# A change to a kernel

A Trainium2 kernel in Tile. Each change is traced through the code before it is run; then its result is given, and at the end why.

## The inputs

From the reference program:

~~~python
D_MODEL = 1024
BATCH = 1
SEQ = 2048
DEPTH = 1
DEC_BATCH = 8
DEC_SEQ = 4
PAST_LEN = 16384
PAGE_SIZE = 128
D_MIX = D_MODEL
D_RWKV = D_MIX // 2
D_POOL = D_MIX - D_RWKV
HEAD_SIZE = 64
N_HEADS = D_RWKV // HEAD_SIZE
D_DECAY_LORA = 64
D_AAA_LORA = 64
POOL_WINDOWS = (2, 4, 8, 16)
N_POOL_GROUPS = len(POOL_WINDOWS)
POOL_GROUP = D_POOL // N_POOL_GROUPS
POOL_BUF = max(POOL_WINDOWS) - 1
D_SHIFT = 3 * D_RWKV + D_DECAY_LORA + D_AAA_LORA
D_IN = D_SHIFT + D_RWKV + 2 * D_POOL
NORM_EPS = 1e-6
GN_EPS = 64e-5
L2_EPS = 1e-12
kernel_name = "hymba_rwkv7_pool_decode_step"
_drawn_inputs = setup_inputs
def setup_inputs(seed: int = 0) -> dict:
    key = jax.random.key(seed)
    ks = jax.random.split(key, 24)
    n = jax.random.normal
    L = DEPTH
    return {
        "x_prompt": n(ks[0], (BATCH, SEQ, D_MODEL), jnp.float32),
        "x_sample": n(ks[1], (DEC_BATCH, DEC_SEQ, D_MODEL), jnp.float32),
        "state_shift": n(ks[2], (L, DEC_BATCH, D_SHIFT), jnp.float32),
        "state_wkv": 0.3 * n(ks[3], (L, DEC_BATCH, N_HEADS, HEAD_SIZE, HEAD_SIZE), jnp.float32),
        "state_pool": n(ks[4], (L, DEC_BATCH, POOL_BUF, D_POOL), jnp.float32),
        "norm_w": 1.0 + 0.05 * n(ks[5], (L, D_MODEL), jnp.float32),
        "w_in": n(ks[6], (L, D_MODEL, D_IN), jnp.float32) * D_MODEL ** -0.5,
        "mu_shift": jax.random.uniform(ks[7], (L, D_SHIFT), jnp.float32),
        "w_decay_b": 0.1 * n(ks[8], (L, D_DECAY_LORA, D_RWKV), jnp.float32) * D_DECAY_LORA ** -0.5,
        "w0": n(ks[9], (L, D_RWKV), jnp.float32),
        "w_aaa_b": 0.5 * n(ks[10], (L, D_AAA_LORA, D_RWKV), jnp.float32) * D_AAA_LORA ** -0.5,
        "a0": 0.1 * n(ks[11], (L, D_RWKV), jnp.float32),
        "k_k": 0.85 + 0.1 * n(ks[12], (L, D_RWKV), jnp.float32),
        "k_a": 1.0 + 0.1 * n(ks[13], (L, D_RWKV), jnp.float32),
        "r_k": 0.1 * n(ks[14], (L, N_HEADS, HEAD_SIZE), jnp.float32),
        "gn_w": 1.0 + 0.05 * n(ks[15], (L, D_RWKV), jnp.float32),
        "gn_b": 0.02 * n(ks[16], (L, D_RWKV), jnp.float32),
        "pool_w": n(ks[17], (L, N_POOL_GROUPS, POOL_GROUP, POOL_GROUP), jnp.float32) * POOL_GROUP ** -0.5,
        "pool_scale": 0.5 + 0.1 * n(ks[18], (L, D_POOL), jnp.float32),
        "w_out": n(ks[19], (L, D_MIX, D_MODEL), jnp.float32) * D_MIX ** -0.5,
        "norm_f": 1.0 + 0.05 * n(ks[20], (D_MODEL,), jnp.float32),
    }
def setup_inputs(seed=0):
    import zlib
    import numpy as np
    out = dict(_drawn_inputs(seed))
    spreads = {}
    factors = {'w_decay_b': 4.87, 'gn_w': 3.021, 'gn_b': 7.329}
    for name, (base, spread) in spreads.items():
        noise = np.random.default_rng([zlib.crc32(name.encode()), seed]).standard_normal(out[name].shape)
        drawn = base * np.exp(spread * noise) if base else spread * noise
        out[name] = __import__('jax').numpy.asarray(drawn.astype(out[name].dtype))
    for name, factor in factors.items():
        out[name] = (out[name] * factor).astype(out[name].dtype)
    return out
~~~

## The kernel

This version passes the check below. Parts that the changes do not touch are left out, as marked.

~~~python
import math
from contextlib import ExitStack
import concourse.bass as bass
import concourse.tile as tile
from concourse import mybir
from concourse.masks import make_identity
from concourse._compat import with_exitstack
F32 = mybir.dt.float32
F32R = mybir.dt.float32r
I32 = mybir.dt.int32
AF = mybir.ActivationFunctionType
ALU = mybir.AluOpType
P = 128
T = 2048
D = 1024
G = 512
NG = T // G
KC = D // P
NPAIR = 4
CH = 64
NCH = G // CH
NM = 25
DECAY_C = math.exp(-0.5)
NORM_EPS = 1e-6
GN_EPS = 64e-5
L2_EPS = 1e-12
WINS = (2, 4, 8, 16)
SB, ST = 8, 4
NS = SB * ST
XB = 12
MU, NW, W0, A0, KK, KA, RK, GW, GB, PSC, NPAR = 0, 13, 21, 25, 29, 33, 37, 41, 45, 49, 53
def rsqrt_newton(nc, pool, out, v, shape, nm, iters=3):
    u = pool.tile(shape, F32, tag="nwt", name=f"nwt_{nm}", bufs=2)
    nc.vector.tensor_scalar(out=out.bitcast(I32), in0=v.bitcast(I32), scalar1=1, scalar2=None,
                            op0=ALU.logical_shift_right)
    nc.vector.tensor_scalar(out=out.bitcast(I32), in0=out.bitcast(I32), scalar1=-1, scalar2=0x5F3759DF,
                            op0=ALU.mult, op1=ALU.add)
    for _ in range(iters):
        nc.vector.tensor_tensor(out=u, in0=out, in1=out, op=ALU.mult)
        nc.vector.scalar_tensor_tensor(out=u, in0=u, scalar=-0.5, in1=v, op0=ALU.mult, op1=ALU.mult)
        nc.vector.scalar_tensor_tensor(out=out, in0=u, scalar=1.5, in1=out, op0=ALU.add, op1=ALU.mult)
@with_exitstack
def tile_trunk(ctx, tc, xT, xtok, xsT, xstok, par, w_in, wlora, pool_w, w_out, norm_f, st_shift, st_wkv, st_pool,
               y_p, y_s, nsh_p, nwkv_p, npool_p, nsh_s, nwkv_s, npool_s):
    nc = tc.nc
    V, A, PE, GP = nc.vector, nc.scalar, nc.tensor, nc.gpsimd
    mult, add, sub = ALU.mult, ALU.add, ALU.subtract
    cp = ctx.enter_context(tc.tile_pool(name="cp", bufs=1))
    sb = ctx.enter_context(tc.tile_pool(name="sb", bufs=2))
    ps = ctx.enter_context(tc.tile_pool(name="ps", bufs=1, space=bass.MemoryType.PSUM))
    dr = ctx.enter_context(tc.tile_pool(name="dr", bufs=2, space=bass.MemoryType.DRAM))
    do = ctx.enter_context(tc.tile_pool(name="do", bufs=1, space=bass.MemoryType.DRAM))
    def bank(tag, name, bufs, shape=(P, 512)):
        return ps.tile(list(shape), F32, tag=tag, name=name, bufs=bufs)
    ident = cp.tile([P, P], F32, tag="ident", name="ident")
    make_identity(nc, ident)
    ones = cp.tile([P, P], F32, tag="ones", name="ones")
    GP.memset(ones, 1.0)
    bones = cp.tile([P, P], F32, tag="bones", name="bones")
    GP.memset(bones, 0.0)
    for h in range(2):
        GP.memset(bones[64 * h:64 * h + 64, 64 * h:64 * h + 64], 1.0)
    rmask = cp.tile([P, NCH, CH], F32, tag="rmask", name="rmask")
    GP.memset(rmask, 1.0)
    GP.memset(rmask[:, :, 0:1], 0.0)
    dmask = cp.tile([P, 8, 32], F32, tag="dmask", name="dmask")
    GP.memset(dmask, 0.0)
    dm2 = dmask.rearrange("p m t -> p (m t)")
    for q in range(4):
        GP.memset(dm2[32 * q:32 * q + 32, q::36], 1.0)
    cinv = cp.tile([P, 16], F32, tag="cinv", name="cinv")
    for t in range(16):
        GP.memset(cinv[:, t:t + 1], 1.0 / (t + 1))
    pr = cp.tile([P, NPAR], F32, tag="pr", name="pr")
    nc.sync.dma_start(pr, par)
    om = cp.tile([P, 13], F32, tag="om", name="om")
    V.tensor_scalar(out=om, in0=pr[:, MU:MU + 13], scalar1=-1.0, scalar2=1.0, op0=mult, op1=add)
    h0 = cp.tile([P, 8], F32, tag="h0", name="h0")
    V.tensor_scalar(out=h0, in0=pr[:, W0:W0 + 8], scalar1=0.5, scalar2=None, op0=mult)
    nkk = cp.tile([P, 4], F32, tag="nkk", name="nkk")
    V.tensor_scalar(out=nkk, in0=pr[:, KK:KK + 4], scalar1=-0.5, scalar2=None, op0=mult)
    hka = cp.tile([P, 4], F32, tag="hka", name="hka")
    V.tensor_scalar(out=hka, in0=pr[:, KA:KA + 4], scalar1=0.5, scalar2=None, op0=mult)
    oka = cp.tile([P, 4], F32, tag="oka", name="oka")
    V.tensor_scalar(out=oka, in0=pr[:, KA:KA + 4], scalar1=-0.5, scalar2=1.0, op0=mult, op1=add)
    lw = sb.tile([P, 512], F32, tag="t1", name="lw")
    nc.sync.dma_start(lw, wlora[0])
    lwx = sb.tile([P, 512], F32, tag="t1", name="lwx")
    nc.sync.dma_start(lwx, wlora[1])
    lwh = cp.tile([P, 2, 512], F32R, tag="lwh", name="lwh")
# ... lines 91 to 94 left out
    lwl = cp.tile([P, 512], F32R, tag="lwl", name="lwl")
    V.tensor_tensor(out=lwl[0:64], in0=lw[0:64], in1=lwh[0:64, 0, :].bitcast(F32), op=sub)
    V.tensor_tensor(out=lwl[64:128], in0=lw[64:128], in1=lwh[64:128, 1, :].bitcast(F32), op=sub)
    pw = cp.tile([P, 4, P], F32, tag="pw", name="pw")
    nc.sync.dma_start(pw, pool_w)
    carry = cp.tile([P, 13], F32, tag="carry", name="carry")
    V.memset(carry, 0.0)
    pcarry = cp.tile([P, 4, 15], F32, tag="pcarry", name="pcarry")
    V.memset(pcarry, 0.0)
    sst = cp.tile([P, NPAIR, 2, CH], F32, tag="sst", name="sst")
    V.memset(sst[64:128], 0.0)
    lam2 = []
    for i in range(2):
        l = cp.tile([P, NCH, CH + 1], F32, tag=f"lam{i}", name=f"lam{i}")
        V.memset(l[:, :, 0:1], 1.0)
        lam2.append(l)
    o_d = do.tile([8, P, T], F32, tag="o_d", name="o_d")
    spr = cp.tile([P, NM, NS], F32, tag="spr", name="spr")
    def rstd_of(ss, n, k, nm):
        rs = sb.tile([P, 4], F32, tag="rs", name=f"rs_{nm}")
        sm = sb.tile([P, 4], F32, tag="sm", name=f"sm_{nm}")
        V.tensor_tensor(out=sm[:n, :k], in0=ss[:n, :k, 0], in1=ss[:n, :k, 1], op=add)
        V.tensor_scalar(out=sm[:n, :k], in0=sm[:n, :k], scalar1=1.0 / D, scalar2=NORM_EPS, op0=mult, op1=add)
        rsqrt_newton(nc, sb, rs[:n, :k], sm[:n, :k], [n, k], nm)
        return rs
    def sumsq(x, out, nm):
        j = sb.tile([P, 512], mybir.dt.bfloat16, tag="tmp", name=f"junk_{nm}", bufs=3)
        A.activation(j[:x.shape[0]], x, AF.Square, accum_out=out)
    def split_x(kc, x_kc, rb, hi, lo, nm):
        xn = sb.tile([P, 512], F32, tag="xn", name=f"xn_{nm}_{kc}")
        n = x_kc.shape[-1]
        V.scalar_tensor_tensor(out=xn[:, :n], in0=x_kc, scalar=pr[:, NW + kc:NW + kc + 1], in1=rb, op0=mult, op1=mult)
        xv = xn[:, :n]
        if len(hi.shape) == 3:
            xv = xv.rearrange("p (a b) -> p a b", a=2)
        A.activation(hi, xv, AF.Copy)
        V.tensor_tensor(out=lo, in0=xv, in1=hi.bitcast(F32), op=sub)
    def bcast_rows(rs, cols, n, nm):
        rb = bank("mm", f"rb_{nm}", 2)
        for i in range(cols):
            dg = sb.tile([P, P], F32, tag="sn", name=f"dg_{nm}_{i}")
            V.tensor_scalar(out=dg[:n, :n], in0=ident[:n, :n], scalar1=rs[:n, i:i + 1], scalar2=None, op0=mult)
            PE.matmul(rb[:, i * n:(i + 1) * n], ones[:n, :], dg[:n, :n], start=True, stop=True)
        rbs = sb.tile([P, cols * n], F32, tag=f"rbs{cols}", name=f"rbs_{nm}", bufs=1)
        A.activation(rbs, rb[:, :cols * n], AF.Copy)
        return rbs
    def stats(g, ret):
        def one(rows, n, k, nm):
            ss = sb.tile([P, 4, 2], F32, tag="ss", name=f"ss_{nm}")
            for i in range(k):
                for f in range(2):
                    t = sb.tile([P, 512], F32, tag="xr", name=f"xt_{nm}_{i}_{f}")
                    nc.sync.dma_start(t[:n], rows[i * n:(i + 1) * n, f * 512:(f + 1) * 512])
                    sumsq(t[:n], ss[:n, i, f:f + 1], f"{nm}_{i}_{f}")
                    yield
            rs = rstd_of(ss, n, k, nm)
            yield
            yield
            return bcast_rows(rs, k, n, nm)
        ret["rb"] = yield from one(xtok[g * G:(g + 1) * G, :], P, 4, f"g{g}")
        if g == NG - 1:
            yield
            ret["rbs"] = yield from one(xstok, NS, 1, "s")
            ret["sxr"] = sb.tile([P, KC, NS], F32, tag="sxr", name="sxr", bufs=1)
            nc.sync.dma_start(ret["sxr"], xsT)
    def prep_x(g, st, xs, kcs):
        last = g == NG - 1
        n = G + NS if last else G
        for kc in kcs:
            xr = sb.tile([P, 512], F32, tag="xr", name=f"xr_{g}_{kc}")
            nc.sync.dma_start(xr, xT[kc, :, g * G:(g + 1) * G])
            hi = sb.tile([P, n], F32R, tag="xh", name=f"xh_{g}_{kc}", bufs=XB)
            lo = sb.tile([P, n], F32R, tag="xl", name=f"xl_{g}_{kc}", bufs=XB)
            halves = lambda t: t.rearrange("p (a b) -> p a b", a=2)
            tok = (lambda t: halves(t)[:, :, 0:256]) if last else (lambda t: t)
            split_x(kc, xr, st["rb"], tok(hi), tok(lo), f"g{g}")
            if last:
                split_x(kc, st["sxr"][:, kc, :], st["rbs"], halves(hi)[:, :, 256:272], halves(lo)[:, :, 256:272], "s")
            xs.append((hi, lo))
            yield
    def proj(g, m, xs):
        raw = sb.tile([P, KC, P], F32, tag="wr", name=f"wr_{g}_{m}")
        nc.sync.dma_start(raw, w_in[m])
        hi = sb.tile([P, KC, P], F32R, tag="wh", name=f"wh_{g}_{m}")
        lo = sb.tile([P, KC, P], F32R, tag="wl", name=f"wl_{g}_{m}")
        A.activation(hi, raw, AF.Copy)
        V.tensor_tensor(out=lo, in0=raw, in1=hi.bitcast(F32), op=sub)
        last = g == NG - 1
        segs = []
        w = 272 if last else 512
        for s in range(2 if last else 1):
            pp = bank("pp", f"pp_{g}_{m}_{s}", 2)
            c = slice(s * w, (s + 1) * w)
            for kc in range(KC):
                xh, xl = xs[kc]
                PE.matmul(pp[:, :w], hi[:, kc, :], xh[:, c], start=(kc == 0), stop=False)
                PE.matmul(pp[:, :w], hi[:, kc, :], xl[:, c], start=False, stop=False)
                PE.matmul(pp[:, :w], lo[:, kc, :], xh[:, c], start=False, stop=(kc == KC - 1))
                if kc % (4 if last else 2) == (3 if last else 1):
                    yield
            if last:
                A.activation(spr[:, m, 16 * s:16 * s + 16], pp[:, 256:272], AF.Copy)
                segs.append((pp, 256 * s, 256))
            else:
                segs.append((pp, 0, G))
        return segs
    def shift(g, m, segs, tag, bufs=2):
        t1 = sb.tile([P, 512], F32, tag="t1", name=f"t1_{g}_{m}")
        o = sb.tile([P, 512], F32, tag=tag, name=f"{tag}_{g}_{m}", bufs=bufs)
        mu = pr[:, MU + m:MU + m + 1]
        for pp, a, n in segs:
            e = a + n
            A.activation(t1[:, a:e], pp[:, :n], AF.Identity, scale=om[:, m:m + 1])
            V.scalar_tensor_tensor(out=o[:, a + 1:e], in0=pp[:, 0:n - 1], scalar=mu, in1=t1[:, a + 1:e],
                                   op0=mult, op1=add)
            V.scalar_tensor_tensor(out=o[:, a:a + 1], in0=carry[:, m:m + 1], scalar=mu, in1=t1[:, a:a + 1],
                                   op0=mult, op1=add)
            V.tensor_copy(carry[:, m:m + 1], pp[:, n - 1:n])
        return o
    def lora_in(g, pp):
        xs = shift(g, 12, pp, "tmp", 3)
        sw = sb.tile([P, 512], F32R, tag="sw", name=f"sw_{g}", bufs=1)
        sa = sb.tile([P, 512], F32R, tag="sa", name=f"sa_{g}", bufs=1)
        th = sb.tile([P, 512], F32, tag="t1", name=f"lth_{g}")
        A.activation(th[0:64], xs[0:64], AF.Tanh)
        A.activation(sw[0:64], th[0:64], AF.Copy)
        V.tensor_tensor(out=sw[64:128], in0=th[0:64], in1=sw[0:64].bitcast(F32), op=sub)
        A.activation(sa[64:128], xs[64:128], AF.Copy)
        V.tensor_tensor(out=sa[0:64], in0=xs[64:128], in1=sa[64:128].bitcast(F32), op=sub)
        return sw, sa
    def lora_out(g, j, w, st):
        z = bank("mm", f"z_{g}_{j}_{w}", 2)
        c = slice(j * P, (j + 1) * P)
        PE.matmul(z, lwh[:, w, c], st, start=True, stop=False)
        r = slice(64 * w, 64 * w + 64)
        PE.matmul(z, lwl[r, c], st[r], start=False, stop=True)
        t = sb.tile([P, 512], F32, tag=f"th{w}", name=f"th{w}_{g}_{j}", bufs=1)
        A.activation(t, z, AF.Tanh, scale=0.5, bias=h0[:, 4 * w + j:4 * w + j + 1])
        return t
    def gate(g, m, segs, tag):
        t1 = sb.tile([P, 512], F32, tag="t1", name=f"gt_{g}_{m}")
        sg = sb.tile([P, 512], F32, tag=tag, name=f"{tag}_{g}_{m}", bufs=2 if tag == "sg" else 1)
        for pp, a, n in segs:
            A.activation(t1[:, a:a + n], pp[:, :n], AF.Tanh, scale=0.5)
            V.scalar_tensor_tensor(out=sg[:, a:a + n], in0=t1[:, a:a + n], scalar=1.0, in1=pp[:, :n], op0=add, op1=mult)
        return sg
    def c3(ap):
        return ap.rearrange("p (c t) -> p c t", t=CH)
    alive = [0]
    lanes = {"prod": [], "solve": [], "chain": [], "x": [], "tail": []}
    def step(lane, n=1):
        q = lanes[lane]
        for _ in range(n):
            if not q:
                return
            try:
                next(q[0])
            except StopIteration:
                q.pop(0)
    def drain(lane):
        while lanes[lane]:
            step(lane)
    def run(gen):
        for i, _ in enumerate(gen):
            step("prod")
            step("solve")
            step("chain", 2)
            step("x")
            step("tail")
    def pair_front(g, j, xs, lst, u):
        nm = f"{g}_{j}"
        sw, sa = lst
        ths = lora_out(g, j, 0, sw)
        tha = lora_out(g, j, 1, sa)
        V.tensor_scalar(out=ths, in0=ths, scalar1=0.5, scalar2=0.5, op0=mult, op1=add)
        cs = sb.tile([P, 512], F32, tag="cs", name=f"cs_{nm}", bufs=1)
        V.tensor_tensor_scan(out=cs, data0=rmask.rearrange("p c t -> p (c t)"), data1=ths, initial=0.0,
                             op0=mult, op1=add)
        lam = lam2[(g * NPAIR + j) % 2]
        A.activation(lam[:, :, 1:], c3(cs), AF.Exp, scale=-DECAY_C)
        A.activation(cs, cs, AF.Exp, scale=DECAY_C)
        lc = sb.tile([P, 2, NCH], F32, tag="lc", name=f"lc_{nm}", bufs=3)
        for h in range(2):
            A.activation(lc[64:128, h, :], lam[64 * h:64 * h + 64, :, CH], AF.Copy)
        u["lc"] = lc
        k = shift(g, 4 + j, (yield from proj(g, 4 + j, xs)), "kps", 1)
        while alive[0] >= 2:
            for l in ("prod", "solve", "chain"):
                step(l)
        alive[0] += 1
        AR = sb.tile([P, 2, NCH, P], F32, tag="AR", name=f"AR_{nm}")
        BK = sb.tile([P, 2, NCH, P], F32, tag="BK", name=f"BK_{nm}", bufs=1)
        kk2 = sb.tile([P, 512], F32, tag="tmp", name=f"kk2_{nm}", bufs=3)
        A.activation(kk2, k, AF.Square, scale=pr[:, KK + j:KK + j + 1])
        V.scalar_tensor_tensor(out=AR[:, 1, :, 0:64], in0=c3(k), scalar=pr[:, KK + j:KK + j + 1],
                               in1=lam[:, :, 0:CH], op0=mult, op1=mult)
        V.tensor_tensor(out=cs, in0=k, in1=cs, op=mult)
        ab = sb.tile([P, 512], F32, tag="tmp", name=f"ab_{nm}", bufs=3)
        A.activation(ab, tha, AF.Identity, scale=nkk[:, j:j + 1], bias=nkk[:, j:j + 1])
        V.tensor_tensor(out=BK[:, 1, :, 64:128], in0=c3(cs), in1=c3(ab), op=mult)
        A.activation(tha, tha, AF.Identity, scale=hka[:, j:j + 1], bias=oka[:, j:j + 1])
        V.tensor_tensor(out=BK[:, 1, :, 0:64], in0=c3(cs), in1=c3(tha), op=mult)
        nc.sync.dma_start(BK[64:128, 0], BK[0:64, 1])
        sq = bank("mm", f"sq_{nm}", 2)
        PE.matmul(sq, bones, kk2, start=True, stop=True)
        sqs = sb.tile([P, 512], F32, tag="tmp", name=f"sqs_{nm}", bufs=3)
        A.activation(sqs, sq, AF.Copy)
        dS = dr.tile([2, 2, NCH, 32], F32, tag="dS", name=f"dS_{nm}")
        for h in range(2):
            for b in range(2):
                nc.sync.dma_start(dS[b, h:h + 1],
                                    sqs[64 * h:64 * h + 1].rearrange("p (c b t) -> p b c t", b=2, t=32)[:, b])
        r = shift(g, j, (yield from proj(g, j, xs)), "rps", 1)
        V.tensor_tensor(out=AR[:, 1, :, 64:128], in0=c3(r), in1=lam[:, :, 1:], op=mult)
        nc.sync.dma_start(AR[64:128, 0], AR[0:64, 1])
        prod = sb.tile([P, 512], F32, tag="tmp", name=f"prod_{nm}", bufs=3)
        V.scalar_tensor_tensor(out=c3(prod), in0=AR[:, 1, :, 64:128], scalar=pr[:, RK + j:RK + j + 1],
                               in1=BK[:, 1, :, 0:64], op0=mult, op1=mult)
        u.update(AR=AR, BK=BK, dS=dS)
        lanes["prod"].append(products(g, j, u))
        v = shift(g, 8 + j, (yield from proj(g, 8 + j, xs)), "vps", 2)
        u["v"] = v
        bo = bank("mm", f"bo_{nm}", 2)
        PE.matmul(bo, bones, prod, start=True, stop=True)
        bv = sb.tile([P, 512], F32, tag="bv", name=f"bv_{nm}")
        V.tensor_tensor(out=bv, in0=bo, in1=v, op=mult)
        u["bv"] = bv
        u["sg"] = gate(g, 13 + j, (yield from proj(g, 13 + j, xs)), "sg")
    def products(g, j, u):
        nm = f"{g}_{j}"
        AR, BK = u["AR"], u["BK"]
        for _ in range(2):
            yield
        HT = sb.tile([P, 2, NCH, 64], F32, tag="HT", name=f"HT_{nm}")
        BKt = sb.tile([P, 2, NCH, 64], F32, tag="BKt", name=f"BKt_{nm}")
        for c2 in range(NCH // 2):
            pa = bank("pa", f"pa_{nm}_{c2}", 1, (P, 2, 2, P))
            for h in range(2):
                for c in range(2):
                    cc = 2 * c2 + c
                    PE.matmul(pa[:, h, c, :], BK[64:128, h, cc, :], AR[64:128, h, cc, :], start=True, stop=True)
            cr = slice(2 * c2, 2 * c2 + 2)
            A.activation(HT[0:64, :, cr, :], pa[64:128, :, :, 0:64], AF.Copy)
            A.activation(HT[64:128, :, cr, :], pa[64:128, :, :, 64:128], AF.Copy)
            A.activation(AR[0:64, :, cr, :], pa[0:64], AF.Copy)
            yield
        v = AR[0:64].rearrange("p h c (s t) -> p (h c) s t", s=2)
        GP.affine_select(out=v, in_=v, pattern=[[0, 2 * NCH], [1, 2], [1, 64]], compare_op=ALU.is_ge, fill=0.0,
                         base=-1, channel_multiplier=-1)
        v = HT[64:128].rearrange("p h c t -> p (h c) t")
        GP.affine_select(out=v, in_=v, pattern=[[0, 2 * NCH], [1, 64]], compare_op=ALU.is_ge, fill=0.0,
                         base=0, channel_multiplier=-1)
        for h in range(2):
            tr = bank("tr", f"trb_{nm}_{h}", 1, (P, NCH, 64))
            for c in range(NCH):
                PE.transpose(tr[:, c, :], BK[64:128, h, c, :], ident[64:128, 64:128])
            A.activation(BKt[:, h], tr, AF.Copy)
            yield
        u.update(HT=HT, BKt=BKt)
        lanes["solve"].append(solve(g, j, u))
    def solve(g, j, u):
        nm = f"{g}_{j}"
        HT, dS = u["HT"], u["dS"]
        dA = dr.tile([2, 16, 32, 32], F32, tag="dA", name=f"dA_{nm}")
        TT = HT.rearrange("i h c t -> i (h c) t")
        for b in range(2):
            nc.sync.dma_start(dA[b].rearrange("p i t -> i p t"), TT[32 * b:32 * b + 32, :, 32 * b:32 * b + 32])
        L = sb.tile([P, 32, 32], F32, tag="L", name=f"L_{nm}", bufs=1)
        a2 = sb.tile([P, 32], F32, tag="a2", name=f"a2_{nm}")
        for q in range(4):
            nc.sync.dma_start(a2[32 * q:32 * q + 32], dS.rearrange("b h c t -> (b h c) t"))
            nc.sync.dma_start(L[32 * q:32 * q + 32], dA.rearrange("b p i t -> (b p) i t"))
        for _ in range(3):
            yield
        V.tensor_scalar(out=a2, in0=a2, scalar1=L2_EPS, scalar2=None, op0=add)
        V.reciprocal(a2, a2)
        V.tensor_tensor(out=L, in0=L, in1=a2.unsqueeze(1).broadcast_to([P, 32, 32]), op=mult)
        X = sb.tile([P, 8, 32], F32, tag="X", name=f"X_{nm}", bufs=1)
        V.tensor_tensor(out=X, in0=dmask, in1=a2.unsqueeze(1).broadcast_to([P, 8, 32]), op=mult)
        for i in range(31):
            n, w = i // 4 + 1, 31 - i
            tm = sb.tile([P, 80], F32, tag="Xt", name=f"Xt_{nm}_{i}")
            tm = tm[:, :n * w].rearrange("p (n w) -> p n w", w=w)
            V.tensor_tensor(out=tm, in0=X[:, :n, i:i + 1].broadcast_to([P, n, w]),
                            in1=L[:, i:i + 1, i + 1:].broadcast_to([P, n, w]), op=mult)
            V.tensor_tensor(out=X[:, :n, i + 1:], in0=X[:, :n, i + 1:], in1=tm, op=add)
            if i % 4 == 3:
                yield
        dX = dr.tile([2, 16, 8, 4, 32], F32, tag="dX", name=f"dX_{nm}")
        for q in range(4):
            nc.sync.dma_start(dX.rearrange("b p m q t -> q (b p) m t")[q], X[32 * q:32 * q + 32])
        GP.memset(TT[32:64, :, 0:32], 0.0)
        for b in range(2):
            nc.sync.dma_start(TT[32 * b:32 * b + 32, :, 32 * b:32 * b + 32],
                                dX[b].rearrange("p m q t -> (m q) p t"))
        for _ in range(3):
            yield
        T11 = sb.tile([32, 16, 32], F32, tag="tmp", name=f"T11_{nm}", bufs=3)
        V.transpose(T11, TT[0:32, :, 0:32])
        yield
        q1 = bank("mm", f"q1_{nm}", 2, (P, 16, 32))
        for p in range(16):
            PE.matmul(q1[32:64, p, :], TT[0:32, p, 32:64], T11[:, p, :], start=True, stop=True)
        qs = sb.tile([64, 16, 32], F32, tag="tmp", name=f"qs_{nm}", bufs=3)
        A.activation(qs[32:64], q1[32:64], AF.Copy)
        yield
        q2 = bank("mm", f"q2_{nm}", 2, (P, 16, 32))
        for p in range(16):
            PE.matmul(q2[0:32, p, :], qs[32:64, p, :], TT[32:64, p, 32:64], start=True, stop=True)
        A.activation(TT[0:32, :, 32:64], q2[0:32], AF.Copy)
        lanes["chain"].append(pair_chain(g, j, u))
    def pair_chain(g, j, u):
        nm = f"{g}_{j}"
        AR, HT, BKt, lc, v = u["AR"], u["HT"], u["BKt"], u["lc"], u["v"]
        Y = bank("py", f"Y_{nm}", 1, (P, NCH // 2, 2, 64))
        def stacks(c2):
            s = sb.tile([P, 2, 2, 2, 64], F32, tag="SV", name=f"SV_{nm}_{c2}")
            tr = bank("tr", f"trv_{nm}_{c2}", 1, (P, 4, 64))
            for c in range(2):
                cc = 2 * c2 + c
                PE.transpose(tr[0:64, 2 * c:2 * c + 2].rearrange("p h v -> p (h v)"),
                             v[:, cc * CH:(cc + 1) * CH], ident)
            A.activation(s[0:64].rearrange("p c h s v -> p (c h) s v"),
                         tr[0:64].unsqueeze(2).broadcast_to([64, 4, 2, 64]), AF.Copy)
            return s
        cur = stacks(0)
        A.activation(cur[64:128, 0, :, 0, :], sst[64:128, j], AF.Copy)
        for cc in range(NCH):
# ... lines 423 to 434 left out
            pc = sb.tile([64, 2, 64], F32, tag="pc", name=f"pc_{nm}_{cc}")
# ... lines 436 to 443 left out
            sn = sb.tile([P, 2, 64], F32, tag="sn", name=f"sn_{nm}_{cc}")[64:128]
            V.tensor_tensor(out=sn, in0=ch[64:128, 2], in1=sv[64:128, :, 0, :], op=add)
            V.tensor_tensor(out=dst, in0=sn, in1=lc[64:128, :, cc:cc + 1].broadcast_to([64, 2, 64]), op=mult)
            yo = slice(64 * c, 64 * c + 64)
            for h in range(2):
                PE.matmul(Y[yo, c2, h, :], AR[:, h, cc, 64:128], sv[:, h, 0, :], start=True, stop=False)
                PE.matmul(Y[yo, c2, h, :], HT[64:128, h, cc, :], sv[64:128, h, 1, :], start=False, stop=True)
            yield
        yield from pair_back(g, j, u, Y)
    def group_norm(Y, yn, n, k, nm):
        bs = sb.tile([P, 8, 6], F32, tag="bs", name=f"bs_{nm}")
        for i in range(k):
            V.bn_stats(out=bs[:n, i, :], in_=Y[:, i, :])
        st = sb.tile([P, 4, 8], F32, tag="st", name=f"st_{nm}")
        mean, dif, var, rs = (st[:n, i, :k] for i in range(4))
        b = bs[:n, :k]
        V.tensor_tensor(out=mean, in0=b[:, :, 1], in1=b[:, :, 4], op=add)
        V.tensor_tensor(out=dif, in0=b[:, :, 1], in1=b[:, :, 4], op=sub)
        V.tensor_tensor(out=var, in0=b[:, :, 2], in1=b[:, :, 5], op=add)
        V.tensor_tensor(out=dif, in0=dif, in1=dif, op=mult)
        V.scalar_tensor_tensor(out=var, in0=dif, scalar=16.0, in1=var, op0=mult, op1=add)
        V.tensor_scalar(out=var, in0=var, scalar1=1.0 / 64, scalar2=GN_EPS, op0=mult, op1=add)
        V.tensor_scalar(out=mean, in0=mean, scalar1=0.5, scalar2=None, op0=mult)
        rsqrt_newton(nc, sb, rs, var, [n, k], nm)
        V.tensor_tensor(out=yn, in0=Y, in1=mean.unsqueeze(2).broadcast_to([n, k, 64]), op=sub)
        V.tensor_tensor(out=yn, in0=yn, in1=rs.unsqueeze(2).broadcast_to([n, k, 64]), op=mult)
    def pair_back(g, j, u, Y):
        nm = f"{g}_{j}"
        yn = sb.tile([P, 8, 64], F32, tag="tmp", name=f"yn_{nm}", bufs=3)
        group_norm(Y.rearrange("p a h v -> p (a h) v"), yn, P, 8, nm)
        for _ in range(3):
            yield
        tr = bank("tr", f"try_{nm}", 1)
        for i in range(4):
            PE.transpose(tr[:, i * P:(i + 1) * P], yn[:, 2 * i:2 * i + 2, :].rearrange("p h v -> p (h v)"), ident)
        o1 = sb.tile([P, 512], F32, tag="o1", name=f"o1_{nm}", bufs=1)
        V.scalar_tensor_tensor(out=o1, in0=tr, scalar=pr[:, GW + j:GW + j + 1], in1=u["bv"], op0=mult, op1=add)
        og = sb.tile([P, 512], F32, tag="og", name=f"og_{nm}", bufs=1)
        V.scalar_tensor_tensor(out=og, in0=o1, scalar=pr[:, GB + j:GB + j + 1], in1=u["sg"], op0=add, op1=mult)
        nc.sync.dma_start(o_d[j, :, g * G:(g + 1) * G], og)
        alive[0] -= 1
    def pool_sums(gi, ext, n, mk):
        w = WINS[gi]
        src, lo, width = ext, 0, 1
        while width < w:
            need = 15 - (w - 2 * width)
            m = 15 + n - need
            dst = mk(m)
            a = need - lo
            V.tensor_tensor(out=dst, in0=src[..., a:a + m], in1=src[..., a - width:a - width + m], op=add)
            src, lo, width = dst, need, 2 * width
        return src
    def pool_group(g, i, xs, nxs, nst):
        nm = f"{g}_{i}"
        w = WINS[i]
        pp = yield from proj(g, 17 + i, xs)
        ue = sb.tile([P, 15 + G], F32, tag="ue", name=f"ue_{nm}", bufs=1)
        V.tensor_copy(ue[:, 0:15], pcarry[:, i, :])
        for q, a, n in pp:
            A.activation(ue[:, 15 + a:15 + a + n], q[:, :n], AF.Copy)
        V.tensor_copy(pcarry[:, i, :], ue[:, G:])
        cnt = [0]
        def mk(m):
            cnt[0] += 1
            t = sb.tile([P, 15 + G], F32, tag="tmp", name=f"us_{nm}_{cnt[0]}", bufs=3)
            return t[:, :m]
        tot = pool_sums(i, ue, G, mk)
        d = sb.tile([P, 512], F32, tag="o1", name=f"d_{nm}", bufs=1)
        if g == 0:
            V.tensor_scalar(out=tot[:, w - 1:], in0=tot[:, w - 1:], scalar1=1.0 / w, scalar2=None, op0=mult)
            V.tensor_tensor(out=tot[:, :w - 1], in0=tot[:, :w - 1], in1=cinv[:, :w - 1], op=mult)
            V.tensor_tensor(out=d, in0=tot, in1=ue[:, 15:], op=sub)
        else:
            V.scalar_tensor_tensor(out=d, in0=tot, scalar=1.0 / w, in1=ue[:, 15:], op0=mult, op1=sub)
        if i == NPAIR - 1 and g < NG - 1:
            drain("x")
            lanes["x"].append(prep_x(g + 1, nst, nxs, range(XB - KC, KC)))
        sg = gate(g, 21 + i, (yield from proj(g, 21 + i, xs)), "th0")
        po = bank("mm", f"po_{nm}", 2)
        PE.matmul(po, pw[:, i, :], d, start=True, stop=True)
        og = sb.tile([P, 512], F32, tag="og", name=f"ogp_{nm}", bufs=1)
        V.scalar_tensor_tensor(out=og, in0=po, scalar=pr[:, PSC + i:PSC + i + 1], in1=sg, op0=mult, op1=mult)
        nc.sync.dma_start(o_d[4 + i, :, g * G:(g + 1) * G], og)
    def b32(ap, k):
        return ap.unsqueeze(2).broadcast_to([P, k, NS])
    slabs = [("BKt", 1024, 2), ("BKt", 1024, 2), ("HT", 1024, 2)]
    slabs += [(t, 512, b) for t, b in (("xn", 2), ("xn", 2), ("t1", 2), ("t1", 2), ("sw", 1), ("sa", 1), ("th0", 1),
                                       ("th1", 1), ("cs", 1), ("rbs4", 1), ("bv", 2), ("bv", 2), ("sg", 2), ("sg", 2),
                                       ("o1", 1), ("og", 1))]
    slab = {"at": 0, "n": 0}
    def F(shape, nm):
        n = math.prod(shape[1:])
        if slab["at"] + n > slab["n"]:
            t, slab["n"], k = slabs.pop(0)
            slab["t"] = sb.tile([P, slab["n"]], F32, tag=t, name="slab_" + nm, bufs=k)
            slab["at"] = 0
        v = slab["t"][:shape[0], slab["at"]:slab["at"] + n]
        slab["at"] += n
        d = "abcd"[:len(shape) - 1]
        if len(shape) == 2:
            return v
        return v.rearrange(f"p ({' '.join(d)}) -> p {' '.join(d)}", **{x: y for x, y in zip(d, shape[1:])})
    def sample(ret):
        seq = lambda ap: ap.rearrange("p m (b t) -> p m b t", t=ST)
        bm = F([32, 2, SB, ST], "s_bm")
        GP.memset(bm, 1.0)
        for s in range(2):
            GP.affine_select(out=bm[:, s], in_=bm[:, s], pattern=[[ST, SB], [1, ST]], compare_op=ALU.is_ge, fill=0.0,
                             base=s - 1, channel_multiplier=-1)
            GP.affine_select(out=bm[:, s], in_=bm[:, s], pattern=[[-ST, SB], [0, ST]], compare_op=ALU.is_ge,
                             fill=0.0, base=0, channel_multiplier=1)
        bq = F([32, SB], "s_bq")
        GP.memset(bq, 1.0)
        GP.affine_select(out=bq, in_=bq, pattern=[[-ST, SB]], compare_op=ALU.is_ge, fill=0.0, base=0,
                         channel_multiplier=1)
        GP.affine_select(out=bq, in_=bq, pattern=[[ST, SB]], compare_op=ALU.is_ge, fill=0.0, base=ST - 1,
                         channel_multiplier=-1)
        yield
# ... lines 562 to 569 left out
        V.tensor_tensor(out=pv, in0=pv, in1=p13, op=sub)
        V.tensor_tensor(out=pv, in0=pv, in1=b32(pr[:, MU:MU + 13], 13), op=mult)
        V.tensor_tensor(out=pv, in0=pv, in1=p13, op=add)
        lw = sb.tile([P, 512], F32, tag="ue", name="s_lw", bufs=1)
# ... lines 574 to 577 left out
        for w in range(2):
# ... lines 579 to 586 left out
            A.activation(t, t, AF.Tanh, scale=0.5)
            th.append(t)
        yield
        ths, tha = th
        V.tensor_scalar(out=ths, in0=ths, scalar1=0.5, scalar2=0.5, op0=mult, op1=add)
        yield
        rm = F([P, 4 * SB, ST], "s_rm")
        GP.memset(rm, 1.0)
        GP.memset(rm[:, :, 0:1], 0.0)
        cs = F([P, 4, NS], "s_cs")
        fl = lambda ap: ap.rearrange("p a b -> p (a b)")
        V.tensor_tensor_scan(out=fl(cs), data0=fl(rm), data1=fl(ths), initial=0.0, op0=mult, op1=add)
# ... lines 599 to 607 left out
        AR = F([P, 4, 2, NS], "s_AR")
        BK = F([P, 4, 2, NS], "s_BK")
        t = F([P, 4, NS], "s_t")
        kk = F([P, 4, NS], "s_kk")
        V.tensor_tensor(out=kk, in0=k, in1=b32(pr[:, KK:KK + 4], 4), op=mult)
        V.tensor_tensor(out=seq(AR[:, :, 0, :]), in0=seq(kk), in1=lam[:, :, :, 0:ST], op=mult)
        V.tensor_tensor(out=seq(AR[:, :, 1, :]), in0=seq(r), in1=lam[:, :, :, 1:], op=mult)
        V.tensor_tensor(out=kk, in0=kk, in1=kk, op=mult)
        V.tensor_tensor(out=cs, in0=k, in1=cs, op=mult)
        V.tensor_tensor(out=t, in0=tha, in1=b32(nkk, 4), op=mult)
        V.tensor_tensor(out=t, in0=t, in1=b32(nkk, 4), op=add)
        V.tensor_tensor(out=BK[:, :, 0, :], in0=cs, in1=t, op=mult)
        V.tensor_tensor(out=t, in0=tha, in1=b32(hka, 4), op=mult)
        V.tensor_tensor(out=t, in0=t, in1=b32(oka, 4), op=add)
        V.tensor_tensor(out=BK[:, :, 1, :], in0=cs, in1=t, op=mult)
        yield
        pd = F([P, 4, NS], "s_pd")
        V.tensor_tensor(out=pd, in0=AR[:, :, 1, :], in1=BK[:, :, 1, :], op=mult)
        V.tensor_tensor(out=pd, in0=pd, in1=b32(pr[:, RK:RK + 4], 4), op=mult)
        bo = bank("mm", "s_bo", 2)
        PE.matmul(bo[:, :4 * NS], bones, fl(pd), start=True, stop=True)
        bv = F([P, 4, NS], "s_bv")
        V.tensor_tensor(out=bv, in0=bo[:, :4 * NS].rearrange("p (j n) -> p j n", n=NS), in1=v, op=mult)
# ... lines 631 to 641 left out
        V.tensor_scalar(out=dd, in0=dn[0:NS, 0:8], scalar1=L2_EPS, scalar2=None, op0=add)
# ... lines 643 to 645 left out
        for s, nm in ((0, "s_Ab"), (1, "s_Ak")):
# ... lines 647 to 652 left out
            V.tensor_tensor(out=a, in0=pa[0:NS],
                            in1=bm.rearrange("p s b t -> p s (b t)").unsqueeze(1).broadcast_to([32, 8, 2, NS]),
                            op=mult)
            am.append(a)
        Ab, Ak = am
        yield
# ... lines 659 to 671 left out
        for hd in range(8):
            s0 = sb.tile([64, SB, 64], F32, tag="SV", name=f"s_s0_{hd}")
# ... lines 674 to 684 left out
        for hd in range(8):
            PE.matmul(pp[0:NS, hd, :], p1m[:, hd, 0, :], ident[0:64, 0:64], start=True, stop=False)
            PE.matmul(pp[0:NS, hd, :], Ak[:, hd, 0, :], vt[:, hd, :], start=False, stop=True)
        d64 = dd.unsqueeze(2).broadcast_to([32, 8, 64])
        P0 = F([32, 8, 64], "s_P0")
        A.activation(P0, pp[0:NS], AF.Copy)
        sa = F([32, 8, 64], "s_sa")
        V.tensor_tensor(out=sa, in0=P0, in1=d64, op=mult)
# ... lines 693 to 700 left out
        Y = bank("py", "s_Y", 1, (P, 8, 64))
# ... lines 702 to 705 left out
        yield
        bq3 = bq.unsqueeze(2).broadcast_to([32, SB, 64])
        for hd in range(8):
            rh = sb.tile([64, SB, 64], F32, tag="vps", name=f"s_rh_{hd}")
            V.tensor_tensor(out=rh[0:32], in0=sa[:, hd:hd + 1, :].broadcast_to([32, SB, 64]), in1=bq3, op=mult)
            V.tensor_tensor(out=rh[32:64], in0=vt[:, hd:hd + 1, :].broadcast_to([32, SB, 64]), in1=bq3, op=mult)
            un = bank("mm", f"s_un{hd}", 2, (P, SB, 64))
            PE.matmul(un[0:64], bt[:, hd, :], rh, start=True, stop=True)
            s0 = sb.tile([64, SB, 64], F32, tag="SV", name=f"s_s1_{hd}")
            nc.sync.dma_start(s0, st_wkv[:, hd])
            V.tensor_tensor(out=s0, in0=un[0:64], in1=s0, op=add)
            V.tensor_tensor(out=s0, in0=s0, in1=lc[:, hd // 2, hd % 2, :].unsqueeze(2).broadcast_to([64, SB, 64]),
                            op=mult)
            nc.sync.dma_start(nwkv_s[:, hd], s0)
# ... lines 720 to 729 left out
        V.tensor_tensor(out=o4, in0=tr[:, :4 * NS].rearrange("p (j n) -> p j n", n=NS), in1=b32(pr[:, GW:GW + 4], 4),
                        op=mult)
        V.tensor_tensor(out=o4, in0=o4, in1=b32(pr[:, GB:GB + 4], 4), op=add)
        V.tensor_tensor(out=o4, in0=o4, in1=bv, op=add)
# ... lines 734 to 743 left out
        for i in range(4):
            c = [0]
            def mk(m):
                c[0] += 1
                return sb.tile([P, SB, 20], F32, tag="pc", name=f"s_us_{i}_{c[0]}")[:, :, :m]
            ue = ues[i // 2][:, i % 2]
            tot = pool_sums(i, ue, ST, mk)
            d = sb.tile([P, SB, ST], F32, tag="sn", name=f"s_d_{i}")
# ... lines 752 to 754 left out
        V.tensor_tensor(out=og[:, 4:8, :], in0=po[:, :4 * NS].rearrange("p (j n) -> p j n", n=NS),
                        in1=b32(pr[:, PSC:PSC + 4], 4), op=mult)
# ... lines 757 to 762 left out
        V.tensor_tensor(out=og, in0=og, in1=sg, op=mult)
        ret["s"] = og
        yield
    def load_wout():
        out = {}
        spare = [sb.tile([P, n, 512], F32R, tag=t, name="wo1_" + t, bufs=b)
                 for t, n, b in (("BK", 4, 1), ("L", 2, 1), ("HT", 2, 2))]
        spots = [t[:, i, :] for t in spare for i in range(t.shape[1])]
        for n in range(2):
            for c in range(8):
                raw = sb.tile([P, 512], F32, tag="xr", name=f"wo_{c}_{n}")
                nc.sync.dma_start(raw, w_out[c, :, n * 512:(n + 1) * 512])
                if n == 0 or c < XB - 8:
                    hi = sb.tile([P, 512], F32R, tag="xh", name=f"woh_{c}_{n}", bufs=XB)
                    lo = sb.tile([P, 512], F32R, tag="xl", name=f"wol_{c}_{n}", bufs=XB)
                else:
                    hi, lo = spots[2 * (c - XB + 8):2 * (c - XB + 8) + 2]
                A.activation(hi, raw, AF.Copy)
                V.tensor_tensor(out=lo, in0=raw, in1=hi.bitcast(F32), op=sub)
                out[c, n] = (hi, lo)
        return out
    def out_tile(o, res, dst, n, wo, nm):
        hi = sb.tile([P, KC, P], F32R, tag="wh", name=f"oh_{nm}")
        lo = sb.tile([P, KC, P], F32R, tag="wl", name=f"ol_{nm}")
        A.activation(hi[:, :, :n], o, AF.Copy, scale=0.5)
        V.scalar_tensor_tensor(out=lo[:, :, :n], in0=o, scalar=0.5, in1=hi[:, :, :n].bitcast(F32), op0=mult, op1=sub)
        x = sb.tile([P, D], F32, tag="AR", name=f"xo_{nm}")
        nc.sync.dma_start(x[:n], res)
        ss = sb.tile([P, 4, 2], F32, tag="ss", name=f"ss_{nm}")
        for f in range(2):
            pp = bank("pp", f"po_{nm}_{f}", 2)
            for c in range(8):
                wh, wl = wo[c, f]
                PE.matmul(pp[:n], hi[:, c, :n], wh, start=(c == 0), stop=False)
                PE.matmul(pp[:n], hi[:, c, :n], wl, start=False, stop=False)
                PE.matmul(pp[:n], lo[:, c, :n], wh, start=False, stop=(c == 7))
                if c % 2:
                    yield
            V.tensor_tensor(out=x[:n, f * 512:(f + 1) * 512], in0=pp[:n], in1=x[:n, f * 512:(f + 1) * 512], op=add)
            sumsq(x[:n, f * 512:(f + 1) * 512], ss[:n, 0, f:f + 1], f"{nm}_{f}")
        rs = rstd_of(ss, n, 1, nm)
        for f in range(2):
            c = slice(f * 512, (f + 1) * 512)
            V.scalar_tensor_tensor(out=x[:n, c], in0=x[:n, c], scalar=rs[:n, 0:1], in1=nf[f][:n], op0=mult, op1=mult)
        nc.sync.dma_start(dst, x[:n])
    def main():
        st, xs = {}, []
        for _ in stats(0, st):
            pass
        for _ in prep_x(0, st, xs, range(KC)):
            pass
        for g in range(NG):
            nst, nxs = {}, []
            lst = lora_in(g, (yield from proj(g, 12, xs)))
            for j in range(NPAIR):
                if g < NG - 1:
                    if j == 1:
                        lanes["x"].append(stats(g + 1, nst))
                    if j == 3:
                        lanes["x"].append(prep_x(g + 1, nst, nxs, range(XB - KC)))
                yield from pair_front(g, j, xs, lst, {})
                yield from pool_group(g, j, xs, nxs, nst)
            drain("x")
            st, xs = nst, nxs
        drain("prod")
    run(main())
    nc.sync.dma_start(nsh_p, carry)
    nc.sync.dma_start(npool_p, pcarry)
    nf = []
    for f, t in enumerate(("kps", "rps")):
        nf.append(sb.tile([P, 512], F32, tag=t, name=f"nf{f}", bufs=1))
        nc.sync.dma_start(nf[f], norm_f[f * 512:(f + 1) * 512].partition_broadcast(P))
    wo = load_wout()
    og = {}
    def outs():
        for i in range(T // P):
            o = sb.tile([P, KC, P], F32, tag="wr", name=f"oi_{i}")
            if i >= T // P - 4:
                drain("solve")
                while alive[0]:
                    step("chain")
            nc.sync.dma_start(o, o_d[:, :, i * P:(i + 1) * P].rearrange("c p t -> p c t"))
            yield from out_tile(o, xtok[i * P:(i + 1) * P, :], y_p[i * P:(i + 1) * P, :], P, wo, f"o{i}")
            if "s" in og and "done" not in og:
                og["done"] = True
                yield from out_tile(og["s"], xstok, y_s, NS, wo, "os")
        drain("tail")
        if "done" not in og:
            yield from out_tile(og["s"], xstok, y_s, NS, wo, "os")
    def tail():
        drain("solve")
        yield
        while alive[0]:
            yield
        nc.sync.dma_start(nwkv_p, sst[64:128])
        yield from sample(og)
    lanes["tail"] = [tail()]
    run(outs())
def kernel(x_prompt, x_sample, state_shift, state_wkv, state_pool, norm_w, w_in, mu_shift, w_decay_b, w0, w_aaa_b, a0,
           k_k, k_a, r_k, gn_w, gn_b, pool_w, pool_scale, w_out, norm_f):
    import numpy as np
    import concourse.bacc as bacc
    from concourse.bass_utils import run_bass_kernel_spmd
    a = lambda v: np.asarray(v)
    c = np.ascontiguousarray
    xp = a(x_prompt).reshape(T, D)
    xs = a(x_sample).reshape(NS, D)
    vecs = [mu_shift, norm_w, w0, a0, k_k, k_a, r_k, gn_w, gn_b, pool_scale]
    par = c(np.concatenate([a(v).reshape(-1, P) for v in vecs], 0).T)
    wd, wa = a(w_decay_b)[0], a(w_aaa_b)[0]
    ins = {
        "xT": c(xp.T).reshape(KC, P, T),
        "xtok": c(xp),
        "xsT": c(xs.reshape(NS, KC, P).transpose(2, 1, 0)),
        "xstok": c(xs),
        "par": par,
        "w_in": c(a(w_in)[0].reshape(KC, P, NM, P).transpose(2, 1, 0, 3)),
        "wlora": c(np.stack([np.concatenate([wd, wa], 0), np.concatenate([wa, wd], 0)])),
        "pool_w": c(a(pool_w)[0].transpose(1, 0, 2)),
        "w_out": c(a(w_out)[0].reshape(8, P, D)),
        "norm_f": c(a(norm_f)),
        "st_shift": c(a(state_shift)[0].reshape(SB, 13, P).transpose(2, 1, 0)),
        "st_wkv": c(a(state_wkv)[0].transpose(3, 1, 0, 2)),
        "st_pool": c(a(state_pool)[0].reshape(SB, 15, 4, P).transpose(3, 2, 0, 1)),
    }
    outs = {
        "y_p": (T, D), "y_s": (NS, D), "nsh_p": (P, 13), "nwkv_p": (64, NPAIR, 2, 64), "npool_p": (P, 4, 15),
        "nsh_s": (P, 13, SB), "nwkv_s": (64, 8, SB, 64), "npool_s": (P, 4, SB, 15),
    }
    nc = bacc.Bacc("TRN2", target_bir_lowering=False, num_devices=1)
    args = [nc.dram_tensor("in_" + n, v.shape, mybir.dt.from_np(v.dtype), kind="ExternalInput").ap()
            for n, v in ins.items()]
    args += [nc.dram_tensor("out_" + n, s, F32, kind="ExternalOutput").ap() for n, s in outs.items()]
    with tile.TileContext(nc) as tc:
        tile_trunk(tc, *args)
    r = run_bass_kernel_spmd(nc, [{"in_" + n: v for n, v in ins.items()}], core_ids=[0]).results[0]
    g = lambda n: np.asarray(r["out_" + n])
    return (
        g("y_p").reshape(1, T, D),
        g("y_s").reshape(SB, ST, D),
        c(g("nsh_p").T).reshape(1, 1, 13 * P),
        c(g("nwkv_p").transpose(1, 2, 3, 0)).reshape(1, 1, 8, 64, 64),
        c(g("npool_p").transpose(2, 1, 0)).reshape(1, 1, 15, 512),
        c(g("nsh_s").transpose(2, 1, 0)).reshape(1, SB, 13 * P),
        c(g("nwkv_s").transpose(2, 1, 3, 0)).reshape(1, SB, 8, 64, 64),
        c(g("npool_s").transpose(2, 3, 1, 0)).reshape(1, SB, 15, 512),
    )
~~~

## The check

Each version is built for the chip and then run in the instruction-level simulator with its race detector on. The run must end, and the outputs must be finite and agree with the reference within bounds. A version can fail by a data race, a semaphore race, a deadlock, NaN or inf, wrong values, a read of memory that it has not written, or a refusal by the build. The simulator fills memory that was never written with NaN and refuses most reads of bytes that still belong to an earlier tile. Tile gives a tile its slot at its first write; tiles of one tag take their slots in the order in which the code first writes them, while other ready work may be reordered; a deadlock over slots is found when the kernel is built.

## Change 1, to the kernel above

~~~diff
--- before.py
+++ after.py
@@ -894,7 +894,8 @@
             for n, v in ins.items()]
     args += [nc.dram_tensor("out_" + n, s, F32, kind="ExternalOutput").ap() for n, s in outs.items()]
     with tile.TileContext(nc) as tc:
-        tile_trunk(tc, *args)
+        with tc.manual_schedule(engines={mybir.EngineType.DVE,mybir.EngineType.PE}):
+            tile_trunk(tc, *args)
     r = run_bass_kernel_spmd(nc, [{"in_" + n: v for n, v in ins.items()}], core_ids=[0]).results[0]
     g = lambda n: np.asarray(r["out_" + n])
     return (
~~~

### Trace

1. The only hunk replaces `tile_trunk(tc, *args)` with the same call inside `with tc.manual_schedule(engines={mybir.EngineType.DVE,mybir.EngineType.PE})`. It touches no shape, index, byte count or tag. It alters the scheduling of all Vector (DVE) and TensorE (PE) instructions; by its name and argument it keeps those two engines in the order the code writes them, while ACT, GpSimd and the DMA queues stay free.

2. New names: `mybir` is imported at file level, and the call is made on the open `tc`. Operands are unchanged, so no new engine or memory legality question arises. Data dependencies are still tracked, so values and races have no new source.

3. A fixed order can hang in one way: an instruction on a pinned engine is the first write of a tile whose slot is released only by instructions written later on a pinned engine. The places to test are tags shared across the interleaved lanes.

4. Trip counts for one pair: four `proj` calls in `pair_front` with 4 yields each, then two in `pool_group`, 24 trips in all. `products` is queued after the r projection. It yields 2 + 4 + 2 times, so its ninth step, on the first pool trip, queues `solve`, which is stepped in that same trip. `solve` yields 3 times, then at i = 3, 7, ..., 27 (7 yields), then 3, then two more, so step 16 queues the chain.

5. Is `o1` (bufs=1) a cycle? `d` takes it and is read by `PE.matmul(po, pw[:, i, :], d, ...)` four trips later. The solve of pair j ends on trip r4 of pair j+1. With the printed yields (pair_chain is partly left out), two chain steps per trip put `pair_back`'s `o1` write on the first trip of the front gate, outside the `d` window. That closes for the steady state as far as printed.

6. Is `tmp` (bufs=3) a cycle? `T11` lives r2 to r3, `qs` r3 to r4, `prod` from after r4 until after v4, and, with the printed yields, `yn` from v4 to the first gate trip. The stats junk tiles fall on k1 to r4 for j = 1, each finished on its own. At most three are live, so no pinned write waits on a later read here.

7. End of main, g = 3, j = 3. Solve step 1 runs on the first pool trip, and 8 pool trips exist, so exactly 8 steps have run. Steps 1 to 3 are bare waits in the yields. Step 4 reaches i = 3 and step 8 reaches i = 19. `drain("x")` and `drain("prod")` do not step solve. The reads `in1=L[:, i:i + 1, i + 1:]` for i = 20 to 30 are therefore not yet written in program order.

8. Next comes `wo = load_wout()`, before `run(outs())`. It names `("L", 2, 1)`: tag `L`, bufs=1, the tag of `L_3_3`. Does it write there? For n = 1, `c < XB - 8` is c < 4. So c = 4 takes spots 0 and 1, c = 5 takes 2 and 3 (both BK), and c = 6 takes 4 and 5, the two halves of the L tile. `A.activation(hi, raw, AF.Copy)` is its first write and must wait for the sole L slot.

9. Directly after, `V.tensor_tensor(out=lo, in0=raw, in1=hi.bitcast(F32), op=sub)` for c = 6 writes the same tile and reads that `hi`. On DVE in written order it precedes solve's i = 20 multiply, which runs only from the first trip of `run(outs())`. The slot frees after i = 30's multiply by L. That multiply stands behind `lo`, `lo` waits for `hi`, and `hi` waits for the slot. The cycle closes, with ACT unable to break it.

10. Could the solve have advanced further? The `while alive[0] >= 2` loop stands before this pair's products are queued, so it cannot step this solve. Without the pinning, DVE may run i = 20 to 30 before `lo`, which resolves the wait.

11. Remaining `spare` tags in `load_wout`: BK_3_3 is last read by `products`, finished by then. HT has two slots, and HT_3_2 is last needed by the previous chain. These close as far as printed.

12. The certain fault is the single L slot: it depends on printed yields and a single-buffer tag, not on timing. Slot deadlocks are found when the kernel is built, so the forecast is a deadlock reported there.

Verdict before the run: it deadlocks (chance of passing: 5 in 100).

### Result

The version deadlocked.

~~~text
DeadlockException: Deadlock detected!
Tile xo_o1_12761 (needed by I-12762, InstDMACopy from kernel.py::790) is waiting for a slot of tag 'AR' of pool 'sb' (bufs=2); all of that tag's slots are held by AR_3_3_11657, xo_o0_12504.
Tile oi_2_12981 (needed by I-12982, InstDMACopy from kernel.py::844) is waiting for a slot of tag 'wr' of pool 'sb' (bufs=2); all of that tag's slots are held by oi_0_12498, oi_1_12755.
Tile wo1_L_12408 (needed by I-12492, InstActivation from kernel.py::780) is waiting for a slot of tag 'L' of pool 'sb' (bufs=1); all of that tag's slots are held by L_3_3_12127.
If the tiles on a line above must be live at the same time, raise bufs= for their tag or give some of them another tag.
  line 896, in kernel: with tile.TileContext(nc) as tc:
~~~

## Trying a fix

Steps 7 to 9 found this fault: line 780's `A.activation` first writes `wo1_L_12408`, whose only slot `L_3_3_12127` holds. The `AR` and `wr` lines follow from it. Pinned DVE needs the last solve written before `load_wout()`, so `drain("solve")` belongs there.

~~~diff
--- before.py
+++ after.py
@@ -833,4 +833,5 @@
         nf.append(sb.tile([P, 512], F32, tag=t, name=f"nf{f}", bufs=1))
         nc.sync.dma_start(nf[f], norm_f[f * 512:(f + 1) * 512].partition_broadcast(P))
+    drain("solve")
     wo = load_wout()
     og = {}
~~~

All 31 reads of `L_3_3` now stand before the first write of `wo1_L`, so the slot frees without reordering DVE. The drained steps add `T11` and `qs` (two of three `tmp` slots) and `q1` and `q2` (two `mm` banks), with none of the pool's still live. The chain of pair 3 merely starts earlier. The main risk is a second slot cycle in `sample`, interleaved with `out_tile` and partly left out. Chance of passing: 83 in 100.

The patched version passed the check.

The pass confirms that writing the last `solve` before `load_wout()` closes the cycle with DVE and PE still pinned; the patched version was not run on a chip. The patch cures the fault and gives up the written interleaving of that solve's remaining steps with `run(outs())`. The forecast's "needs the last solve written before `load_wout()`" asks for more than the fault does: only the DVE instructions up to the multiply of i = 30, the last that reads `L`, had to stand before `lo` of c = 6. The forecast's "All 31 reads" counts the multiplies alone: the in-place scaling also reads `L`, making 32. No other printed place needs mending.

## Why change 1 failed

The check's text gives the rule: a tile takes its slot at its first write, and a slot conflict is found at build. The deadlock and the later pass bear out that a pinned engine's instructions keep their written order, so, on each pinned engine, the instructions that the old tile's release waits for must be written before any instruction of that engine that depends on the new tile. Before the change DVE was not pinned, and its ready multiplies could go ahead of `lo`.

On a chip. The build stops while the instructions are being ordered, so no program exists and nothing reaches a chip.

The trace in hindsight. The forecast was right. Step 9 decided it, on step 7's count of eight solve steps and step 8's spots.

Step 3 is false: "A fixed order can hang in one way: an instruction on a pinned engine is the first write". Here the first write is on unpinned ACT, and the pinned instruction is its reader, as step 9 itself shows.

Step 7 is false in "Steps 1 to 3 are bare waits in the yields": step 1 issues the `dA`, `a2` and `L` DMAs, which first write `L`. The reach to i = 19 stands.

Steps 1 and 3 guess at what `manual_schedule` does; both results agree with the fixed order. Steps 5, 6 and 11 rest partly on the incompletely printed chain. Step 5's "ends on trip r4 of pair j+1" holds only inside a group: after pair 3 the four trips of the next group's `proj(g, 12, xs)` come first, so that solve ends on k4. Step 6's "`T11` lives r2 to r3, `qs` r3 to r4" has the same limit: after pair 3 they fall on k2 to k3 and k3 to k4.

Step 6 is also false in "The stats junk tiles fall on k1 to r4 for j = 1": at g = 2, `stats` also runs `one(xstok, NS, 1, "s")`, whose two junk tiles fall on v4 and the first gate trip. Neither slip bears on the cycle over `L`.

To carry over. When a change fixes an engine's issue order, check each tag whose slots can all be held when a new tile is first written, above all where generators are interleaved: whatever the release of the old tile waits for on that engine, its readers there or the producers of what its readers elsewhere need, must be written before any instruction there that depends on the new tile, even if another engine writes it first.
